# A change to a kernel

A Trainium2 kernel in raw Bass. Each change is traced through the code before it is run; then its result is given, and at the end why.

## The inputs

From the reference program:

~~~python
D_MODEL = 1024
BATCH = 1
SEQ = 256
DEPTH = 2
HEAD_DIM = 64
ROPE_DIM = HEAD_DIM // 4
ROPE_THETA = 500000.0
NORM_EPS = 1e-6
Q_BLOCK = 128
A_HEADS = D_MODEL // 128
A_WIDTH = A_HEADS * HEAD_DIM
A_PATTERNS = ((128, 1), (512, 4), (2048, 16))
B_WIDTH = D_MODEL - A_WIDTH
B_GROUP = 16
B_GROUPS = B_WIDTH // B_GROUP
B_STATE = 64
DT_MIN = 1e-3
DT_MAX = 1e-1
C_HEADS = D_MODEL // HEAD_DIM
C_NOPE = HEAD_DIM - ROPE_DIM
C_VDIM = HEAD_DIM
C_LATENT = D_MODEL // 4
IDX_HEADS = 8
IDX_DIM = 64
TOPK_MAX = 256
C_SPLITS = (C_HEADS * ROPE_DIM, C_HEADS * C_NOPE, C_LATENT, ROPE_DIM, IDX_HEADS * IDX_DIM, IDX_DIM)
C_IN = sum(C_SPLITS) + IDX_HEADS
FF_DENSE = ((8 * D_MODEL // 3 + 127) // 128) * 128
N_EXPERTS = 8
TOP_K_EXPERTS = 2
FF_EXPERT = 7 * D_MODEL // 2
kernel_name = 'hybrid_dilated_s5_dsa_moe_adaln'
~~~

The reference program's inputs, by name, type and shape:

~~~text
x: float32 [1, 256, 1024]
c: float32 [1, 1024]
w_ada: float32 [2, 1024, 6144]
b_ada: float32 [2, 6144]
g_mix: float32 [2, 1024]
g_ffn: float32 [2, 1024]
g_final: float32 [1024]
e_w_in: float32 [1, 1024, 2048]
e_w_out: float32 [1, 1024, 1024]
s5_a_re: float32 [1, 32, 64]
s5_a_im: float32 [1, 32, 64]
s5_log_dt: float32 [1, 32]
s5_b_re: float32 [1, 32, 64, 16]
s5_b_im: float32 [1, 32, 64, 16]
s5_c_re: float32 [1, 32, 16, 64]
s5_c_im: float32 [1, 32, 16, 64]
s5_d: float32 [1, 32, 16]
s5_w_glu: float32 [1, 512, 512]
s5_b_glu: float32 [1, 512]
ff_w_gate: float32 [1, 1024, 2816]
ff_w_up: float32 [1, 1024, 2816]
ff_w_down: float32 [1, 2816, 1024]
o_w_in: float32 [1, 1024, 1880]
o_w_out: float32 [1, 1024, 1024]
mla_g_kv: float32 [1, 256]
mla_w_uk: float32 [1, 256, 16, 48]
mla_w_uv: float32 [1, 256, 16, 64]
moe_w_router: float32 [1, 1024, 8]
moe_b_router: float32 [1, 8]
moe_w_gate: float32 [1, 8, 1024, 3584]
moe_w_up: float32 [1, 8, 1024, 3584]
moe_w_down: float32 [1, 8, 3584, 1024]
~~~

## The kernel

This version passes the check below. Parts that the changes do not touch are left out, as marked.

~~~python
import numpy as np
from contextlib import ExitStack
import concourse.bass as bass
from concourse import mybir
F32 = mybir.dt.float32
F32R = mybir.dt.float32r
U32 = mybir.dt.uint32
I32 = mybir.dt.int32
ALU = mybir.AluOpType
ACT = mybir.ActivationFunctionType
AX = mybir.AxisListType
P = 128
D = 1024
S = 256
NT = S // P
KD = D // P
EPS = 1e-6
HD = 64
ROPE = HD // 4
# ... lines 20 to 27 left out
LAT = D // 4
# ... lines 29 to 31 left out
FW = 512
# ... lines 33 to 35 left out
E = 8
# ... lines 37 to 39 left out
CHUNK, NB = 1024, 4
NCI = 4
NS0, NS1 = 5, 7
# ... lines 43 to 61 left out
C_HM = C_SIN + NT * HALF
# ... lines 63 to 90 left out
        self.nc, self.base, self.size = nc, base, size
# ... lines 92 to 102 left out
    def wait(self):
        if self.reg is None:
            self.eng.wait_ge(self.sem, self.n)
        else:
            self.eng.wait_ge(self.sem, self.reg * self.per + self.n)
# ... lines 108 to 114 left out
def trunk(nc, A, out):
    ctx = ExitStack()
    with ctx:
# ... lines 118 to 123 left out
        gate_row = sb("gate_row", [P, 2, D])
# ... lines 125 to 128 left out
        mod_a = sb("mod_a", [P, 2, KD])
        mod_b = sb("mod_b", [P, 2, KD])
        stat = sb("stat", [P, 32])
        eps = sb("eps", [P, 1])
# ... lines 133 to 139 left out
        AT_UT, AT_ADA, AT_WIDE, AT_WORK = 0, KD * S, KD * S + 6 * D, KD * S + 6 * D + 2 * SLOT
        WORK = 9600
        base = (nc.sbuf_base + 31) // 32 * 32
        arena = sb("arena", [P, AT_WORK + WORK])
        at = Places(nc, base, AT_WORK + WORK).at
        uT = at("uT", AT_UT, [P, KD, S])
# ... lines 146 to 149 left out
        w_hi = at("w_hi", AT_WIDE, [P, NB, CHUNK], F32R)
        w_lo = at("w_lo", AT_WIDE + NB * CHUNK, [P, NB, CHUNK], F32R)
        ps = [ctx.enter_context(nc.psum_tensor(f"ps{i}", [P, 512], F32)) for i in range(8)]
# ... lines 153 to 175 left out
        flat_uT = uT[:, :, :].rearrange("p a b -> p (a b)")
        rope_buf = work[:, WORK - 256:WORK].rearrange("p (a h d) -> p a h d", a=2, h=C_HEADS)
        W0 = Region(work, WORK - 256)
        hn = W0.take(NT, D)
# ... lines 180 to 188 left out
        WA = Region(ada, 6 * D)
# ... lines 190 to 193 left out
        catT = WA.take(KD, S)
# ... lines 195 to 224 left out
        x_in = sem("x_in")
# ... lines 226 to 236 left out
        late_in = sem("late_in")
        fill = [sem(f"slot{i}_filled") for i in range(NS1)]
        weights_used = sem("weights_used")
        ada_done = sem("ada_done")
        part_ready = sem("part_ready")
        hi_ready, lo_ready, chunk_done = sem("hi_ready"), sem("lo_ready"), sem("chunk_done")
        dve_steps, act_steps, pool_steps = sem("dve_steps"), sem("act_steps"), sem("pool_steps")
        c_ready = sem("c_ready")
        mod_summed = sem("mod_summed")
        mod_ready = sem("mod_ready")
        gate_ready = sem("gate_ready")
        h_ready = sem("h_ready")
        rms_ready = sem("rms_ready")
        hn_ready = sem("hn_ready")
        hnT_done = sem("hnT_done")
        uT_ready = sem("uT_ready")
        mix_out_done = sem("mix_out_done")
        out_stored = sem("out_stored")
        tables_ready = sem("tables_ready")
        y_final = sem("y_final")
# ... lines 257 to 268 left out
        router_done = sem("router_done")
# ... lines 270 to 279 left out
        x_hi_ready = sem("x_hi_ready")
        x_ready = sem("x_ready")
        midT_hi_ready = sem("midT_hi_ready")
        experts_done = sem("experts_done")
# ... lines 284 to 288 left out
        scatter_added = sem("scatter_added")
        eps_ready = sem("eps_ready")
        final_steps = sem("final_steps")
# ... lines 292 to 300 stand in the diff
        score = W1.take(KW)
        assert W1.at >= NT * D + 2 * KD * S
        x_hi = at("x_hi", AT_X, [P, KD, S], F32R)
        x_lo = at("x_lo", AT_X + KD * S, [P, KD, S], F32R)
        ckr = W1.take(NT, LAT + ROPE)
        q_i = W1.take(NT, IH, HD)
        k_iw = W1.take(NT, 2 * HD + IH)
        selneg = W1.take(KW)
# ... lines 309 to 315 stand in the diff
        v1 = WA1.take(NT, D)
        W2 = Region(work, WORK, NT * D + 2 * KD * S)
        mid = W2.take(NT, FW)
# ... lines 319 to 347 left out
        final_y = hn
# ... lines 349 to 366 left out
        n_item = [0]
        def item(srcs, k, n, user):
            s = n_item[0] % NS0
            n_item[0] += 1
            got = push(s, [(block_ap(s, k, n), kp(srcs))], user)
            return (block_ap(s, k, n), got)
        ada_items = []
        def ada_item(layer, sec, half):
            a = sec * D + half * 512
            got = item(w_ada[layer, :, a:a + 512], KD, 512, "ada")
            ada_items.append((got, (layer * 6 + sec) * KD + half * 4))
        def e_in_item(i):
            return item(A["e_w_in"][0, :, i * 512:(i + 1) * 512], KD, 512, "weights")
        HALVES = [(sec, half) for sec in (0, 1, 3, 4, 2, 5) for half in range(2)]
        for sec, half in HALVES[:4]:
# ... lines 382 to 385 left out
        for sec, half in HALVES[4:]:
            ada_item(0, sec, half)
        e_out = [item(A["e_w_out"][0, :, i * 512:(i + 1) * 512], KD, 512, "weights") for i in range(2)]
        def ff_pieces(kind, b, slot, n=FW):
            if kind in ("gate", "up"):
# ... lines 391 to 403 stand in the diff
        ff_chunks1 = users["split"]
        ff_chunk = {k: NCI * j for j, k in enumerate(FFK)}
        CB = 3 * NCI
# ... lines 407 to 413 left out
        for sec, half in HALVES[2:4]:
            ada_item(1, sec, half)
        o_cols = [(0, 256), (256, 384), (640, 384), (1024, 272), (1296, 512), (1808, 72)]
        o_in = [item(A["o_w_in"][0, :, a:a + n], KD, n, "split") for a, n in o_cols]
# ... lines 418 to 423 left out
        for sec, half in ((2, 0), (2, 1), (3, 0), (3, 1), (4, 0), (4, 1), (5, 0), (5, 1)):
            ada_item(1, sec, half)
        o_out = [item(A["o_w_out"][0, :, i * 512:(i + 1) * 512], KD, 512, "weights") for i in range(2)]
# ... lines 427 to 449 left out
        out_tok = out.rearrange("o (t p) d -> p (o t) d", p=P)
# ... lines 451 to 494 left out
        def _(sp):
# ... lines 496 to 530 left out
            def moe_load(m, e):
# ... lines 532 to 536 left out
                else:
                    src = A["moe_w_" + kind][0, bass.ds(e, 1), :, b * 512:(b + 1) * 512]
# ... lines 539 to 557 left out
            sp.wait_ge(tables_ready, 1)
            with sp.If(sp.value_load(job_tab[0:1, 2 * E:2 * E + 1], min_val=0, max_val=E) > 0):
                with sp.Fori(0, E) as e:
                    n_e = sp.value_load(job_tab[0:1, bass.ds(e, 1)], min_val=0, max_val=S)
                    with sp.If(n_e > OVER):
                        job = sp.value_load(job_tab[0:1, bass.ds(e + E, 1)], min_val=E, max_val=2 * E)
# ... lines 564 to 572 stand in the diff
            par = lambda i: s5_p[:, i, :]
            def mul(o, a, b):
                step.wait()
                return step(nc.gpsimd.tensor_tensor(o, a, b, ALU.mult))
            def add(o, a, b):
                step.wait()
# ... lines 579 to 635 left out
            pool.wait_ge(h_ready, 12)
            pool.dma_start(gate_row[:, 0, :], A["g_final"].unsqueeze(0).broadcast_to([P, D])).then_inc(late_in, 16)
        @block.tensor
        def _(pe):
            mm = nc.tensor.matmul
# ... lines 641 to 647 stand in the diff
                mm(o, xh, wl, start=False, stop=False)
                return mm(o, xl, wh, start=False, stop=stop)
            def tr(o, i):
                n = i.shape[0]
                return nc.tensor.transpose(o, i, ident[0:n, 0:n])
# ... lines 653 to 661 left out
            def matvec(i, bank):
                (ap, got), row = ada_items[i]
                arrived(got)
                for k in range(KD):
                    j = 32 * (k % 4)
                    w = mm(ps[bank][j:j + 32, :], c_col[:, k:k + 1].broadcast_to([P, 32]), ap[:, k, :],
                           start=k < 4, stop=False, tile_position=(0, j))
                    if k == 0:
                        release(w)
                for q in range(4):
                    j = 32 * q
                    w = mm(ps[bank][j:j + 32, q * P:(q + 1) * P], ident[0:BROWS, row + q:row + q + 1].broadcast_to([BROWS, 32]),
                           bias_rows[0:BROWS, :], start=False, stop=True, tile_position=(0, j))
                w.then_inc(ada_done, 1)
            def columns_of(i, part, bank, c):
                pe.wait_ge(part_ready, i + 1)
                for q in range(4):
                    w = mm(ps[bank][:, c + q:c + q + 1], part[:, q * P:(q + 1) * P], sel_col, start=True, stop=True)
                return w
# ... lines 681 to 712 stand in the diff
                for t in range(NT):
# ... lines 714 to 742 left out
            tr(ps[7][:, 0:n_rows], vec_rows[0:n_rows, :]).then_inc(rows_done, 1)
            pe.wait_ge(dt_in, 16)
            pe.wait_ge(eps_ready, 1)
            mm(ps[6][:, 0:G_S5], row_one, row_dt, start=True, stop=True).then_inc(dt_ready, 1)
            pe.wait_ge(cols_ready, 1)
            pe.wait_ge(bias_in, 16)
            pe.wait_ge(consts_in, 16)
# ... lines 750 to 756 stand in the diff
            matvec(3, 7)
            columns_of(2, parts0[:, 2, :], 4, 8)
            columns_of(3, parts0[:, 3, :], 4, 12).then_inc(mod_summed, 1)
            pe.wait_ge(part_ready, 4)
            s5_transposes()
            pe.wait_ge(uT_ready, 8)
            def s_proj(c):
                ap, got = e_in[3]
# ... lines 765 to 771 left out
            def qkv(s):
                i, t, k = s // 16, (s % 16) // 8, s % 8
                ap, got = e_in[i]
# ... lines 775 to 857 left out
            def glu():
                pe.wait_ge(y_ready, 4)
                ap, got = glu_w
# ... lines 861 to 867 left out
            for pair in range(A_HEADS // 2):
# ... lines 869 to 876 left out
                for hh in (a, a + 1):
# ... lines 878 to 880 left out
                    else:
                        pe.wait_ge(part_ready, 4 + hh)
# ... lines 883 to 911 stand in the diff
                    for j, k in enumerate(ks):
                        w = mm3(o, xh(k, t), xl(k, t), rhs(w_hi, c, j), rhs(w_lo, c, j),
                                first and j == 0, final and j == len(ks) - 1)
                w.then_inc(chunk_done, 1)
            def halves(n):
# ... lines 917 to 928 stand in the diff
                    for i in range(n // P):
                        w = tr(ps[2 + t][:, i * P:(i + 1) * P], mid[:, t, i * P:(i + 1) * P])
                    w.then_inc(midT_done, 1)
            def ff_down(q, u0, first):
                pe.wait_ge(midT_ready, u0 + 2)
                for c in range(NCI):
                    pe.wait_ge(lo_ready, q + c + 1)
# ... lines 936 to 941 left out
            def ff_down_last(q, u0):
                pe.wait_ge(midT_ready, u0 + 2)
                for c in range(NCI):
# ... lines 945 to 949 left out
                    w.then_inc(chunk_done, 1)
            def ff_block(i, first, n=FW):
# ... lines 952 to 954 left out
                rows(q, (0, 1), n, (0, 1))
                ff_T(u0)
# ... lines 957 to 988 stand in the diff
                for k in range(2):
                    w = tr(ps[4][:, k * S + t * P:k * S + (t + 1) * P], ckr[:, t, k * P:(k + 1) * P])
# ... lines 991 to 1058 left out
            for pair in range(C_HEADS // 2):
# ... lines 1060 to 1067 left out
                probsT(n)
                ada_step(pair)
# ... lines 1070 to 1086 stand in the diff
            mm(ps[5][:, E:2 * E], tri, member(1), start=True, stop=False)
            mm(ps[5][:, E:2 * E], ones, member(0), start=False, stop=True)
            mm(ps[5][:, 2 * E:3 * E], ones, member(0), start=True, stop=False)
            mm(ps[5][:, 2 * E:3 * E], ones, member(1), start=False, stop=True).then_inc(pos_done, 1)
# ... lines 1091 to 1105 left out
            def expert(job, g, gather_next):
                def unit(b):
                    return job * MB + (UF + b)
                def chunks(kind, b):
                    return job * CE + (moe_c0 + NCI * moe_at[kind, b])
                def project(kind, b, bank):
                    for c in range(NCI):
                        chunk_mm(chunks(kind, b) + c, c, [ps[bank][:, :]], eh, el, (2 * c, 2 * c + 1), halves(512), 512,
                                 c == 0, c == NCI - 1)
# ... lines 1115 to 1177 left out
        def _(act):
# ... lines 1179 to 1211 left out
            def pads():
                act.wait_ge(s5_in, 16 * 4)
                act.wait_ge(consts_in, 16)
                for i in range(2):
                    for g in range(2):
                        fn(c_pad[:, i, :, g * P_S5:(g + 1) * P_S5], c_in[:, i, :, :], ACT.Copy,
                           scale=cst[:, C_HM + g:C_HM + g + 1]).then_inc(s5_pads, 1)
# ... lines 1219 to 1224 left out
            def s5_weights():
                for i, (dst, scale) in enumerate(((s5_bT[:, 0], 1.0), (s5_bT[:, 1], 1.0), (s5_cT[:, 0], 1.0),
                                                  (s5_cT[:, 1], -1.0), (s5_cT[:, 2], -1.0))):
                    bank = ps[(5, 6, 7, 7, 4)[i]]
                    act.wait_ge(s5_padT, (1, 2, 3, 3, 4)[i])
                    fn(dst, bank[:, :].rearrange("p (t q) -> p t q", t=4), ACT.Copy, scale=scale).then_inc(s5_wT_ready, 1)
            def part_out(i, part, bank, summed=0):
                act.wait_ge(ada_done, i + 1)
                if summed:
                    act.wait_ge(mod_summed, summed)
                fn(part, ps[bank][:, :], ACT.Copy).then_inc(part_ready, 1)
# ... lines 1236 to 1267 stand in the diff
                w = w_hi[0:n, c, 0:src.free_size()]
                fn(w, src, ACT.Copy).then_inc(hi_ready, 1)
            def arrived(slot, value):
                act.wait_ge(fill[slot], value)
# ... lines 1272 to 1291 left out
            def probsT_out(n):
# ... lines 1293 to 1295 left out
                fn(pT[:, n % 2, :], ps[2 + n % 2][:, 0:KW], ACT.Copy).then_inc(pT_ready, 1)
            norm_stats(0)
            for i in range(2):
                part_out(i, parts0[:, i, :], 4 + i)
# ... lines 1300 to 1306 stand in the diff
                act.wait_ge(proj_done, 1 + i)
                fn(s_inT[:, 2 * i:2 * i + 2, :], ps[2 + i][:, :].rearrange("p (c s) -> p c s", c=2), ACT.Copy).then_inc(vs_ready, 1)
            for i in range(4):
                act.wait_ge(proj_done, i + 3)
                t, a = i % 2, (i // 2) * 512
                fn(heads(qk_tok[:, t, a:a + 512], 8)[:, :, ROPE:], heads(ps[i][:, :], 8)[:, :, ROPE:],
                   ACT.Copy).then_inc(nope_done, 1)
# ... lines 1314 to 1360 left out
            def midT_high(u0, w=FW):
                for t in range(NT):
                    act.wait_ge(midT_done, u0 + t + 1)
                    fn(mT_hi[:, t, 0:w // P, :], ps[2 + t][:, 0:w].rearrange("p (i t) -> p i t", t=P), ACT.Copy).then_inc(midT_hi_ready, 1)
            def ff_block(i, w=FW):
# ... lines 1366 to 1368 left out
                midT_high(i * NT)
                item_high(q + NCI, *v("down"), moe_chunk)
# ... lines 1371 to 1392 stand in the diff
                if j in (1, 2):
                    act.wait_ge(chunk_done, proj_end(j))
                    for t in range(NT):
                        fn(q_tok[:, t, 8 * j - 8:8 * j, ROPE:], heads(ps[2 * j + t][:, 0:384], 8), ACT.Copy).then_inc(nope_done, 1)
                if j == 3:
                    act.wait_ge(chunk_done, proj_end(j))
                    for t in range(NT):
                        fn(ckr[:, t, :], ps[6 + t][:, 0:LAT + ROPE], ACT.Copy).then_inc(nope_done, 1)
                if j == 4:
                    act.wait_ge(chunk_done, proj_end(j))
                    for t in range(NT):
                        fn(q_i[:, t, :, ROPE:], heads(ps[t][:, :], 8)[:, :, ROPE:], ACT.Copy).then_inc(nope_done, 1)
            for j in range(6):
                q, (slot, value, _) = o_in[j][1][2], o_in[j][1]
                chunk = ff_chunk_of(o_cols[j][1])
# ... lines 1408 to 1421 stand in the diff
                act.wait_ge(kv_done, i + 1)
                fn(kcat[:, t, 8 * half:8 * half + 8, ROPE:], heads(ps[4 + i][:, 0:384], 8), ACT.Copy).then_inc(kn_ready, 1)
            for i in range(2):
                act.wait_ge(idxT_done, i + 1)
                fn(qiT[:, 2 * i:2 * i + 2, :], ps[4 + i][:, :].rearrange("p (c s) -> p c s", c=2), ACT.Copy).then_inc(idxT_ready, 1)
# ... lines 1427 to 1438 left out
            for pair in range(C_HEADS // 2):
# ... lines 1440 to 1448 left out
                    exps(n + 2, True)
                    exps(n + 3, True)
# ... lines 1451 to 1458 stand in the diff
            UF = FB * NT
            def slots_in(g):
                for i in range(2):
                    act.wait_ge(gather_done, g * 2 + (i + 1))
                    for k in range(4 * i, 4 * i + 4):
                        w = fn(x_e[:, k, :], ps[6 + i][:, (k % 4) * P:(k % 4 + 1) * P], ACT.Identity, scale=mod_a[:, 1, k:k + 1],
                               bias=mod_b[:, 1, k:k + 1])
# ... lines 1466 to 1530 left out
        def _(dve):
# ... lines 1532 to 1534 left out
            def chained(ins):
                step(ins)
                step.wait()
            V.memset(row_one, 1.0)
            V.memset(eps[:, :], EPS).then_inc(eps_ready, 1)
            def columns(i, layer, summed, bank):
                dve.wait_ge(mod_summed, summed)
                m = ps[bank][:, 0:2 * KD].rearrange("p (a k) -> p a k", a=2)
                step(V.tensor_copy(mod_b[:, i, :], m[:, 0, :]))
                V.scalar_tensor_tensor(mod_a[:, i, :], m[:, 1, :], 1.0, g_col[:, 2 * i + layer, :], ALU.add,
                                       ALU.mult).then_inc(mod_ready, 1)
            def low(q, c, src, n=P):
                dve.wait_ge(hi_ready, q + 1)
                f = src.free_size()
                V.tensor_tensor(w_lo[0:n, c, 0:f], src, w_hi[0:n, c, 0:f].bitcast(F32), ALU.subtract).then_inc(lo_ready, 1)
# ... lines 1550 to 1575 stand in the diff
                step(V.tensor_tensor(a, x1, cos(t, n), ALU.mult))
                chained(V.tensor_tensor(b, x2, sin(t, n), ALU.mult))
# ... lines 1578 to 1580 left out
                V.tensor_tensor(dst[:, :, HALF:ROPE], a, b, ALU.add).then_inc(sem_, 1)
# ... lines 1582 to 1595 left out
            def weights_sum(n, l1):
# ... lines 1597 to 1599 left out
                if not l1:
                    for t in range(NT):
                        x = sm[:, q, KOFF[t]:KOFF[t] + KEYS[t]]
                        c = cst[:, C_CNT + KOFF[t]:C_CNT + KOFF[t] + KEYS[t]]
                        step(V.tensor_tensor_reduce(out=x, in0=x, in1=c, scale=1.0, scalar=0.0, op0=ALU.mult, op1=ALU.add,
# ... lines 1605 to 1623 stand in the diff
            chained(V.tensor_tensor(par(ANG), par(LI), par(DT), ALU.mult))
            V.tensor_scalar(par(KK), par(ANG), 1 / (2 * np.pi), ROUND, ALU.mult, ALU.add).then_inc(s5_x, 1)
# ... lines 1626 to 1640 left out
            def level(n):
# ... lines 1642 to 1650 left out
                chained(V.tensor_tensor(c1, c0, er, ALU.mult))
# ... lines 1652 to 1658 stand in the diff
                w = V.tensor_tensor(s1, s1, t, ALU.add)
# ... lines 1660 to 1670 left out
            for o, a, b, c, d, last_op in ((FR, NR, LR, AI, LI, ALU.add), (FI, AI, LR, NR, LI, ALU.subtract)):
# ... lines 1672 to 1677 left out
                else:
# ... lines 1679 to 1685 stand in the diff
                dve.wait_ge(nope_done, i + 1)
# ... lines 1687 to 1727 left out
            for pair in range(A_HEADS // 2):
# ... lines 1729 to 1734 left out
                for c in ((), (0, 1), (2, 3), ())[pair]:
                    t = hn.rearrange("p t d -> p (t d)")[:, c * S:(c + 1) * S]
                    dve.wait_ge(glu_exp, c + 1)
                    chained(V.tensor_scalar(t, t, 1.0, 3e38, ALU.add, ALU.min))
                    chained(V.reciprocal(t, t))
# ... lines 1740 to 1750 stand in the diff
                for t in range(NT):
# ... lines 1752 to 1770 left out
            mids((FB - 1) * NT, ff_last["down"][2], FL)
# ... lines 1772 to 1780 stand in the diff
                if j == 0:
                    for t in range(NT):
                        dve.wait_ge(chunk_done, proj_end(0))
# ... lines 1784 to 1790 left out
            for j in range(6):
                q, slot = o_in[j][1][2], o_in[j][1][0]
                chunk = ff_chunk_of(o_cols[j][1])
# ... lines 1794 to 1806 stand in the diff
                kk = k_iw[:, t, :]
# ... lines 1808 to 1811 left out
                step.wait()
# ... lines 1813 to 1854 left out
            for pair in range(C_HEADS // 2):
# ... lines 1856 to 1858 left out
                if pair + 1 < C_HEADS // 2:
                    mask_max(n + 2, selneg)
# ... lines 1861 to 1871 stand in the diff
            step(V.memset(possel[:, :, E:E + 1], -1.0))
            step(V.memset(comb[:, :, E:E + 1], 0.0))
            step.wait()
            for t in range(NT):
                step(V.max(top[:, t, :], lg[:, t, :]))
            step.wait()
# ... lines 1878 to 1992 left out
            def scattered(job, t, half, bank):
                dve.wait_ge(scatter_done, job * 4 + (2 * t + half + 1))
                y = h[:, t, half * 512:(half + 1) * 512]
                V.tensor_tensor(y, y, ps[bank][:, :], ALU.add).then_inc(scatter_added, 1)
# ... lines 1997 to 2018 left out
            n_jobs = n_over + E
            for half in range(2):
# ... lines 2021 to 2037 stand in the diff
        "s5_log_dt", "s5_b_re", "s5_b_im", "s5_c_re", "s5_c_im", "s5_d", "s5_w_glu", "s5_b_glu",
# ... lines 2039 to 2056 left out
~~~

## The check

Each version is built for the chip and then run in the instruction-level simulator with its race detector on. The run must end, and the outputs must be finite and agree with the reference within bounds. A version can fail by a data race, a semaphore race, a deadlock, NaN or inf, wrong values, a read of memory that it has not written, or a refusal by the build. The simulator fills memory that was never written with NaN and refuses most reads of bytes that still belong to an earlier tile.

## Change 1, to the kernel above

~~~diff
--- before.py
+++ after.py
@@ -292,9 +292,9 @@
         stat_ready = sem("stat_ready")
         W1 = Region(work, WORK - 256)
         q_tok = W1.take(NT, C_HEADS, HD)
-        ctxT = q_tok.rearrange("p t h d -> p (t h d)").rearrange("p (k s) -> p k s", k=KD)
         AT_X = AT_WORK + W1.at
         kcat = W1.take(NT, C_HEADS, HD)
+        ctxT = kcat.rearrange("p t h d -> p (t h d)").rearrange("p (k s) -> p k s", k=KD)
         ckvT = W1.take(2, S)
         qiT = W1.take(4, S)
         kiT = W1.take(S)
@@ -309,7 +309,7 @@
         kr_t = W1.take(ROPE)
         top8 = W1.take(NT, 8)
         parts1 = ada[:, 0:4 * 512].rearrange("p (i n) -> p i n", i=4)
-        parts2 = kcat.rearrange("p t h d -> p (t h d)")[:, 0:2 * 512].rearrange("p (i n) -> p i n", i=2)
+        parts2 = q_tok.rearrange("p t h d -> p (t h d)")[:, 0:2 * 512].rearrange("p (i n) -> p i n", i=2)
         WA1 = Region(ada, 6 * D)
         qT1 = WA1.take(8, S)
         kT1 = WA1.take(8, S)
@@ -391,13 +391,14 @@
                 return [(block_ap(slot, KD, n), kp(A["ff_w_" + kind][0])[:, :, bass.ds(b * FW, n)])]
             return [(block_ap(slot, n // P, D), kp(A["ff_w_down"][0, bass.ds(b * FW, n), :]))]
         FFK = ("gate", "down", "up")
-        ff_slot = {k: (n_item[0] + j) % NS0 for j, k in enumerate(("gate", "up", "down"))}
-        n_item[0] += 3
+        ff_slot = {k: (n_item[0] + j) % NS0 for k, j in (("gate", 0), ("up", 1), ("down", 3))}
+        n_item[0] += 2
         def ff_static(kinds, b, n=FW):
             return {k: push(ff_slot[k], ff_pieces(k, b, ff_slot[k], n), "split") for k in kinds}
         ff_first = ff_static(("gate", "up"), 0)
-        for sec, half in HALVES[:2]:
-            ada_item(1, sec, half)
+        ada_item(1, *HALVES[0])
+        n_item[0] += 1
+        ada_item(1, *HALVES[1])
         static_before = list(stream)
         ff_fill1 = {k: fills[ff_slot[k]] for k in FFK}
         ff_last1 = {k: last[ff_slot[k]] for k in FFK}
@@ -564,9 +565,10 @@
                         for m in range(NI):
                             moe_wait(m, job)
                             moe_load(m, e)
-            sp.wait_ge(y_final, 2)
-            sp.dma_start(out_tok, final_y).then_inc(out_stored, 16)
-            sp.wait_ge(out_stored, 16)
+            for t in range(NT):
+                sp.wait_ge(y_final, t + 1)
+                sp.dma_start(out_tok[:, t, :], final_y[:, t, :]).then_inc(out_stored, 16)
+            sp.wait_ge(out_stored, 16 * NT)
         @block.gpsimd
         def _(pool):
             step = Steps(pool, pool_steps)
@@ -641,7 +643,7 @@
             pending = [False]
             def release(w):
                 if pending[0]:
-                    w.then_inc(weights_used, 1)
+                    w.then_inc(weights_used, int(pending[0]))
                     pending[0] = False
             def mm3(o, xh, xl, wh, wl, start, stop):
                 mm(o, xh, wh, start=start, stop=False)
@@ -681,32 +683,22 @@
             def gate_of(i, part, bank):
                 pe.wait_ge(part_ready, i + 1)
                 mm(ps[bank][:, :], sel_col.broadcast_to([P, P]), part, start=True, stop=True).then_inc(mod_summed, 1)
-            def norm(n):
+            def norm(n, t, base=0):
+                pe.wait_ge(hn_ready, NT * n + t + 1)
+                for k in range(KD):
+                    w = tr(ps[base + 2 * t + k // 4][:, (k % 4) * P:(k % 4 + 1) * P], hn[:, t, k * P:(k + 1) * P])
+                    if k % 4 == 3:
+                        w.then_inc(hnT_done, 1)
+            def norm_first():
                 for t in range(NT):
-                    pe.wait_ge(hn_ready, NT * n + t + 1)
+                    pe.wait_ge(hn_ready, t + 1)
                     for k in range(KD):
                         c = (k % 2) * S + t * P
                         w = tr(ps[k // 2][:, c:c + P], hn[:, t, k * P:(k + 1) * P])
-                        if t == 0 and k == 0:
-                            release(w)
                         if t == NT - 1 and k % 2:
                             w.then_inc(hnT_done, 1)
             def arrived(got):
                 pe.wait_ge(fill[got[0]], got[1])
-            def project(w_item, n, banks, xT, waits=(), last_sem=None):
-                ap, got = w_item
-                arrived(got)
-                for t in range(NT):
-                    if waits:
-                        pe.wait_ge(*waits[t])
-                    for k in range(KD):
-                        w = mm(ps[banks[t]][:, 0:n], xT[:, k, t * P:(t + 1) * P], ap[:, k, 0:n],
-                               start=k == 0, stop=k == KD - 1)
-                        if t == 0 and k == 0 and pending[0]:
-                            w.then_inc(weights_used, 1)
-                            pending[0] = False
-                    w.then_inc(last_sem, 1)
-                pending[0] = True
             def scores_pair(n, qT_, kT_, pair, first=False):
                 if not first:
                     pe.wait_ge(max_ready, n)
@@ -750,7 +742,7 @@
             matvec(0, 4)
             matvec(1, 5)
             columns_of(0, parts0[:, 0, :], 4, 0)
-            norm(0)
+            norm_first()
             pe.wait_ge(s5_dt, 1)
             matvec(2, 6)
             columns_of(1, parts0[:, 1, :], 4, 4)
@@ -883,29 +875,33 @@
                     matvec(4 + hh, 6)
                     if hh == a and pair:
                         ada_step(a - 1)
-            def e_out_part(n, ks):
+            def e_out_part(n, t, ks):
                 ap, got = e_out[n]
                 arrived(got)
-                for t in range(NT):
-                    for k in ks:
-                        w = mm(ps[2 * n + t][:, :], catT[:, k, t * P:(t + 1) * P], ap[:, k, :], start=k == 4, stop=k == 3)
-                        if t == 0 and k == ks[0]:
-                            release(w)
-                    if 3 in ks:
-                        w.then_inc(mix_out_done, 1)
+                for k in ks:
+                    w = mm(ps[2 * n + t][:, :], catT[:, k, t * P:(t + 1) * P], ap[:, k, :], start=k == 4, stop=k == 3)
+                    if k == ks[0]:
+                        release(w)
+                if 3 in ks:
+                    w.then_inc(mix_out_done, 1)
             ada_step(A_HEADS - 2)
             pe.wait_ge(max_ready, A_HEADS)
             pe.wait_ge(glu_ready, 4)
-            e_out_part(0, (4, 5, 6, 7))
+            for t in range(NT):
+                e_out_part(0, t, (4, 5, 6, 7))
             weigh_pair(A_HEADS - 2, v_tok, A_HEADS // 2 - 1, 0)
             ada_step(A_HEADS - 1)
-            e_out_part(1, (4, 5, 6, 7))
+            for t in range(NT):
+                e_out_part(1, t, (4, 5, 6, 7))
             pe.wait_ge(cat_ready, 4)
-            e_out_part(0, (0, 1, 2, 3))
-            pending[0] = True
-            e_out_part(1, (0, 1, 2, 3))
-            pending[0] = True
-            norm(1)
+            pe.wait_ge(gate_ready, 4)
+            e_out_part(0, 0, (0, 1, 2, 3))
+            e_out_part(1, 0, (0, 1, 2, 3))
+            e_out_part(0, 1, (0, 1, 2, 3))
+            norm(1, 0, 4)
+            e_out_part(1, 1, (0, 1, 2, 3))
+            pending[0] = 2
+            matvec(12, 2)
             def chunk_mm(q, c, outs, xh, xl, ks, rhs, n, first, final, signal=True):
                 pe.wait_ge(lo_ready, q + 1)
                 for t, o in enumerate(outs):
@@ -917,12 +913,21 @@
                 return lambda buf, c, j: buf[:, c, j * n:(j + 1) * n]
             xh = lambda k, t: x_hi[:, k, t * P:(t + 1) * P]
             xl = lambda k, t: x_lo[:, k, t * P:(t + 1) * P]
-            def rows(q, banks, n, chunks, norm_n=None):
+            def rows(q, banks, n, chunks):
                 for c in chunks:
-                    if norm_n is not None:
-                        pe.wait_ge(x_ready, KD * norm_n + 2 * c + 2)
                     chunk_mm(q + c, c, [ps[i][:, 0:n] for i in banks], xh, xl, (2 * c, 2 * c + 1), halves(n), n,
                              c == 0, c == NCI - 1)
+            def rows_of(q, bank, n, t, norm_n):
+                for c in range(NCI):
+                    pe.wait_ge(lo_ready, q + c + 1)
+                    if c % 2 == 0:
+                        pe.wait_ge(x_ready, 4 * (norm_n - 1) + 2 * t + c // 2 + 1)
+                    for j in range(2):
+                        k = 2 * c + j
+                        w = mm3(ps[bank][:, 0:n], xh(k, t), xl(k, t), halves(n)(w_hi, c, j), halves(n)(w_lo, c, j),
+                                k == 0, k == KD - 1)
+                    if t == NT - 1:
+                        w.then_inc(chunk_done, 1)
             def ff_T(u0, n=FW):
                 for t in range(NT):
                     pe.wait_ge(mid_ready, u0 + t + 1)
@@ -957,32 +962,40 @@
                 rows(q, (0, 1), n, (2, 3))
                 ff_down(q + NCI, u0, first)
                 rows(q + 2 * NCI, (2, 3), n, range(NCI))
-            rows(ff_first["gate"][2], (0, 1), FW, range(NCI), 0)
+            rows_of(ff_first["gate"][2], 0, FW, 0, 1)
+            norm(1, 1, 4)
+            rows_of(ff_first["gate"][2], 1, FW, 1, 1)
+            matvec(13, 6)
+            pe.wait_ge(part_ready, 13)
             rows(ff_first["up"][2], (2, 3), FW, range(NCI))
+            pe.wait_ge(part_ready, 14)
             ff_block(0, True)
             with pe.Fori(1, FB - 2) as i:
                 ff_block(i, False)
             ff_block(FB - 2, False, FL)
             pe.wait_ge(silu_done, FB * NT)
-            matvec(12, 0)
-            matvec(13, 1)
+            matvec(14, 0)
+            matvec(15, 1)
             ff_T((FB - 1) * NT, FL)
             ff_down_last(ff_last["down"][2], (FB - 1) * NT)
-            pe.wait_ge(part_ready, 14)
-            matvec(14, 0)
-            matvec(15, 1)
-            pe.wait_ge(h_ready, 8)
+            pe.wait_ge(part_ready, 16)
             for i in range(4):
-                w = columns_of(12 + i, parts1[:, i, :], 4, 4 * i)
+                w = columns_of(12 + i, parts1[:, i, :], 2, 4 * i)
             w.then_inc(mod_summed, 1)
-            norm(2)
-            pe.wait_ge(mod_ready, 3)
+            norm(2, 0, 4)
+            norm(2, 1, 4)
             for j, banks in enumerate(((0, 1), (2, 3), (4, 5), (6, 7), (0, 1), (2, 3))):
                 if j == 4:
                     pe.wait_ge(rope_done, 6)
                 if j == 5:
                     pe.wait_ge(nope_done, 6)
-                rows(o_in[j][1][2], banks, o_cols[j][1], range(NCI), 1 if j == 0 else None)
+                if j == 0:
+                    for t in range(NT):
+                        rows_of(o_in[0][1][2], banks[t], o_cols[0][1], t, 2)
+                else:
+                    if j == 1:
+                        pe.wait_ge(mod_ready, 3)
+                    rows(o_in[j][1][2], banks, o_cols[j][1], range(NCI))
             pe.wait_ge(nope_done, 8)
             for t in range(NT):
                 pe.wait_ge(ckv_ready, t + 1)
@@ -1070,17 +1083,30 @@
                 probsT(n + 1)
             weigh_pair(A_HEADS + C_HEADS - 2, v1, C_HEADS // 2 - 1, 4)
             pe.wait_ge(cat_ready, 12)
-            for n in range(2):
-                project(o_out[n], 512, (4 + 2 * n, 5 + 2 * n), ctxT, (), mix_out_done)
-            norm(3)
-            pe.wait_ge(uT_ready, 32)
-            pe.wait_ge(late_in, 16 * 2)
-            for t in range(NT):
+            def o_out_part(n, t):
+                ap, got = o_out[n]
+                arrived(got)
+                for k in range(KD):
+                    w = mm(ps[4 + 2 * n + t][:, :], ctxT[:, k, t * P:(t + 1) * P], ap[:, k, :], start=k == 0, stop=k == KD - 1)
+                w.then_inc(mix_out_done, 1)
+            def router(t):
+                pe.wait_ge(uT_ready, 40 + KD * (t + 1))
                 for k in range(KD):
                     w = mm(ps[4][:, t * E:(t + 1) * E], uT[:, k, t * P:(t + 1) * P], w_r[:, k, :],
                            start=k == 0, stop=k == KD - 1)
                     release(w)
-            w.then_inc(router_done, 1)
+                return w
+            pe.wait_ge(gate_ready, 6)
+            o_out_part(0, 0)
+            o_out_part(1, 0)
+            o_out_part(0, 1)
+            norm(3, 0)
+            o_out_part(1, 1)
+            pending[0] = 2
+            norm(3, 1)
+            pe.wait_ge(late_in, 16 * 2)
+            router(0)
+            router(1).then_inc(router_done, 1)
             pe.wait_ge(member_ready, 1)
             member = lambda t: rt[:, t, 16:24]
             mm(ps[5][:, 0:E], tri, member(0), start=True, stop=True)
@@ -1236,32 +1262,42 @@
             def gate_out(row, half, bank, summed):
                 act.wait_ge(mod_summed, summed)
                 fn(gate_row[:, row, half * 512:(half + 1) * 512], ps[bank][:, :], ACT.Copy).then_inc(gate_ready, 1)
-            def rms(src, junk, width, n):
+            def rms(src, junk, width, t):
+                step(fn(junk, src, ACT.Square, accum_out=stat[:, t:t + 1]))
+                step.wait()
+                fn(stat[:, 2 + t:3 + t], stat[:, t:t + 1], ACT.Sqrt, bias=eps[:, 0:1], scale=1.0 / width).then_inc(rms_ready, 1)
+            def roots():
+                fn(stat[:, 30:31], eps[:, 0:1], ACT.Sqrt)
+            def norm_stats(n):
                 for t in range(NT):
-                    w = fn(junk(t), src(t), ACT.Square, accum_out=stat[:, t:t + 1])
-                    step(w)
-                step.wait()
-                fn(stat[:, 2:4], stat[:, 0:2], ACT.Sqrt, bias=eps[:, 0:1], scale=1.0 / width).then_inc(rms_ready, 1)
-            def norm_stats(n):
-                if n == 0:
-                    act.wait_ge(x_in, 16)
-                elif n < 4:
-                    act.wait_ge(h_ready, 4 * n)
-                else:
-                    act.wait_ge(experts_done, 1)
-                act.wait_ge(eps_ready, 1)
-                rms(lambda t: h[:, t, :], lambda t: hn[:, t, :], D, n)
-            def norm_out(n):
+                    if n == 0:
+                        act.wait_ge(x_in, 16)
+                    elif n < 4:
+                        act.wait_ge(h_ready, 4 * (n - 1) + 2 * t + 2)
+                    else:
+                        act.wait_ge(experts_done, t + 1)
+                    if n:
+                        act.wait_ge(hn_ready, NT * n - NT + t + 1)
+                    rms(h[:, t, :], hn[:, t, :], D, t)
+            def norm_first_out():
+                act.wait_ge(mod_ready, 1)
+                for k in (0, 1, 4, 5):
+                    act.wait_ge(hnT_done, k // 2 + 1)
+                    fn(uT[:, k, :], ps[k // 2][:, (k % 2) * S:(k % 2 + 1) * S], ACT.Identity, scale=mod_a[:, 0, k:k + 1],
+                       bias=mod_b[:, 0, k:k + 1]).then_inc(uT_ready, 1)
+            def norm_out(n, t, base=0):
                 m = n % 2
                 act.wait_ge(mod_ready, n + 1)
-                for k in (0, 1, 4, 5):
-                    act.wait_ge(hnT_done, 4 * n + k // 2 + 1)
-                    fn(uT[:, k, :], ps[k // 2][:, (k % 2) * S:(k % 2 + 1) * S], ACT.Identity, scale=mod_a[:, m, k:k + 1],
-                       bias=mod_b[:, m, k:k + 1]).then_inc(uT_ready, 1)
-            def norm_hi(n):
-                for k in range(KD):
-                    act.wait_ge(uT_ready, KD * n + k + 1)
-                    fn(x_hi[:, k, :], uT[:, k, :], ACT.Copy).then_inc(x_hi_ready, 1)
+                act.wait_ge(hnT_done, 4 * n + 2 * t + 1)
+                for k in range(4):
+                    fn(uT[:, k, t * P:(t + 1) * P], ps[base + 2 * t][:, k * P:(k + 1) * P], ACT.Identity,
+                       scale=mod_a[:, m, k:k + 1], bias=mod_b[:, m, k:k + 1]).then_inc(uT_ready, 1)
+            def norm_hi(n, t):
+                norm_out(n, t, 4)
+                act.wait_ge(uT_ready, KD * (2 * n + t))
+                for half in range(2):
+                    ks, ts = slice(4 * half, 4 * half + 4), slice(t * P, (t + 1) * P)
+                    fn(x_hi[:, ks, ts], uT[:, ks, ts], ACT.Copy).then_inc(x_hi_ready, 1)
             def high(q, c, src, n=P):
                 if not isinstance(q, int) or q >= NB:
                     act.wait_ge(chunk_done, q + 1 - NB)
@@ -1300,7 +1336,7 @@
             pads()
             for i in range(2, 4):
                 part_out(i, parts0[:, i, :], 4 + i)
-            norm_out(0)
+            norm_first_out()
             s5_weights()
             act.wait_ge(s5_pads, 8)
             for i in range(2):
@@ -1371,22 +1407,26 @@
                 act.wait_ge(chunk_done, q + NCI)
                 silus(i * NT + NT, w)
                 item_high(q + 2 * NCI, *v("up"), ff_chunk_of(w))
-            norm_stats(1)
-            act.wait_ge(h_ready, 4)
             item_high(ff_first["gate"][2], *ff_first["gate"][:2], ff_chunk_of(FW))
-            norm_hi(1)
+            roots()
+            for t in range(NT):
+                act.wait_ge(h_ready, 2 * t + 2)
+                rms(h[:, t, :], hn[:, t, :], D, t)
+                if t:
+                    part_out(12, parts1[:, 0, :], 2)
+                norm_hi(1, t)
+            part_out(13, parts1[:, 1, :], 6)
             item_high(ff_first["up"][2], *ff_first["up"][:2], ff_chunk_of(FW))
             act.wait_ge(chunk_done, NCI)
             silus(0)
             with act.Fori(0, FB - 2) as i:
                 ff_block(i)
             ff_block(FB - 2, FL)
-            part_out(12, parts1[:, 0, :], 0)
-            part_out(13, parts1[:, 1, :], 1)
+            part_out(14, parts1[:, 2, :], 0)
+            part_out(15, parts1[:, 3, :], 1)
             midT_high((FB - 1) * NT, FL)
             item_high(ff_last["down"][2], *ff_last["down"][:2], ff_half_chunk)
-            part_out(14, parts1[:, 2, :], 0)
-            part_out(15, parts1[:, 3, :], 1)
+            roots()
             norm_stats(2)
             proj_end = lambda j: o_in[j][1][2] + NCI
             def evac(j):
@@ -1408,14 +1448,15 @@
                 item_high(q, slot, value, chunk, (0, 1))
                 if j == 0:
                     item_high(q, slot, value, chunk, (2, 3))
-                    norm_hi(2)
+                    for t in range(NT):
+                        norm_hi(2, t)
                 else:
                     evac(j - 1)
                     item_high(q, slot, value, chunk, (2, 3))
             act.wait_ge(nope_done, 10)
-            act.wait_ge(x_ready, 2 * KD)
-            rms(lambda t: ckr[:, t, 0:LAT], lambda t: flat_uT[:, t * LAT:(t + 1) * LAT], LAT, 0)
-            step.wait()
+            act.wait_ge(x_ready, KD)
+            for t in range(NT):
+                rms(ckr[:, t, 0:LAT], flat_uT[:, t * LAT:(t + 1) * LAT], LAT, t)
             act.wait_ge(chunk_done, proj_end(5))
             for i in range(4):
                 t, half = i // 2, i % 2
@@ -1451,8 +1492,11 @@
                 if pair:
                     head_out(n - 1, ctxT, pair - 1)
             head_out(A_HEADS + C_HEADS - 1, ctxT, C_HEADS // 2 - 1)
-            norm_stats(3)
-            norm_out(3)
+            roots()
+            for t in range(NT):
+                act.wait_ge(h_ready, 8 + 2 * t + 2)
+                rms(h[:, t, :], hn[:, t, :], D, t)
+                norm_out(3, t)
             act.wait_ge(gap_ready, 1)
             fn(rt[:, :, 40:41], rt[:, :, 41:42], ACT.Exp).then_inc(gap_exp, 1)
             fn(stat[:, 30:31], eps[:, 0:1], ACT.Silu)
@@ -1550,26 +1594,29 @@
             def item_low(q, slot, chunk, chunks=range(NCI)):
                 for c in chunks:
                     low(q + c, c, *chunk(slot, c))
-            def norm_scale(n, count):
+            def rstd(t, count):
                 dve.wait_ge(rms_ready, count)
-                chained(V.reciprocal(stat[:, 4:6], stat[:, 2:4]))
-                for t in range(NT):
-                    V.tensor_scalar(hn[:, t, :], h[:, t, :], stat[:, 4 + t:5 + t], None, ALU.mult).then_inc(hn_ready, 1)
-            def norm_out(n):
+                return V.reciprocal(stat[:, 4 + t:5 + t], stat[:, 2 + t:3 + t])
+            def norm_scale(n, t, count):
+                chained(rstd(t, count))
+                V.tensor_scalar(hn[:, t, :], h[:, t, :], stat[:, 4 + t:5 + t], None, ALU.mult).then_inc(hn_ready, 1)
+            def norm_first_out():
+                for k in (2, 3, 6, 7):
+                    dve.wait_ge(hnT_done, k // 2 + 1)
+                    V.tensor_scalar(uT[:, k, :], ps[k // 2][:, (k % 2) * S:(k % 2 + 1) * S], mod_a[:, 0, k:k + 1],
+                                    mod_b[:, 0, k:k + 1], ALU.mult, ALU.add).then_inc(uT_ready, 1)
+            def norm_out(n, t, base=0):
                 m = n % 2
-                for k in (2, 3, 6, 7):
-                    dve.wait_ge(hnT_done, 4 * n + k // 2 + 1)
-                    V.tensor_scalar(uT[:, k, :], ps[k // 2][:, (k % 2) * S:(k % 2 + 1) * S], mod_a[:, m, k:k + 1], mod_b[:, m, k:k + 1],
-                                    ALU.mult, ALU.add).then_inc(uT_ready, 1)
-            def norm_split(n):
-                m = n % 2
-                for k in range(KD):
-                    dve.wait_ge(hnT_done, 4 * n + k // 2 + 1)
-                    V.tensor_scalar(uT[:, k, :], ps[k // 2][:, (k % 2) * S:(k % 2 + 1) * S], mod_a[:, m, k:k + 1],
-                                    mod_b[:, m, k:k + 1], ALU.mult, ALU.add).then_inc(uT_ready, 1)
-                for k in range(KD):
-                    dve.wait_ge(x_hi_ready, KD * (n - 1) + k + 1)
-                    V.tensor_tensor(x_lo[:, k, :], uT[:, k, :], x_hi[:, k, :].bitcast(F32), ALU.subtract).then_inc(x_ready, 1)
+                dve.wait_ge(hnT_done, 4 * n + 2 * t + 2)
+                for k in range(4, KD):
+                    V.tensor_scalar(uT[:, k, t * P:(t + 1) * P], ps[base + 2 * t + 1][:, (k - 4) * P:(k - 3) * P],
+                                    mod_a[:, m, k:k + 1], mod_b[:, m, k:k + 1], ALU.mult, ALU.add).then_inc(uT_ready, 1)
+            def norm_split(n, t):
+                norm_out(n, t, 4)
+                for half in range(2):
+                    dve.wait_ge(x_hi_ready, 4 * (n - 1) + 2 * t + half + 1)
+                    ks, ts = slice(4 * half, 4 * half + 4), slice(t * P, (t + 1) * P)
+                    V.tensor_tensor(x_lo[:, ks, ts], uT[:, ks, ts], x_hi[:, ks, ts].bitcast(F32), ALU.subtract).then_inc(x_ready, 1)
             def rope(dst, src, t, n, sem_):
                 x1, x2 = src[:, :, 0:HALF], src[:, :, HALF:ROPE]
                 a, b = rope_buf[:, 0, 0:n, :], rope_buf[:, 1, 0:n, :]
@@ -1605,19 +1652,15 @@
                                                     accum_out=den[:, t:t + 1]))
                     step.wait()
                 V.reciprocal(rden, den).then_inc(rden_ready, 1)
-            def residual(gates, m, base, in0=None, bank=4):
+            def residual(t, gates, m, banks, base=None):
                 dve.wait_ge(gate_ready, gates)
-                for i in range(4):
-                    n, t = i // 2, i % 2
-                    if in0 is None:
-                        dve.wait_ge(mix_out_done, base + i + 1)
-                        y = ps[bank + 2 * n + t][:, :]
-                    else:
-                        y = in0(n, t)
-                    tmp = flat_uT[:, i * 512:(i + 1) * 512]
-                    chained(V.tensor_tensor(tmp, y, gate_row[:, m, n * 512:(n + 1) * 512], ALU.mult))
+                for n in range(2):
+                    if base is not None:
+                        dve.wait_ge(mix_out_done, base + 2 * t + n + 1)
+                    y = ps[banks[n]][:, :]
+                    chained(V.tensor_tensor(y, y, gate_row[:, m, n * 512:(n + 1) * 512], ALU.mult))
                     x = h[:, t, n * 512:(n + 1) * 512]
-                    V.tensor_tensor(x, x, tmp, ALU.add).then_inc(h_ready, 1)
+                    V.tensor_tensor(x, x, y, ALU.add).then_inc(h_ready, 1)
             dve.wait_ge(cols_ready, 1)
             dve.wait_ge(s5_dt, 1)
             step(V.tensor_tensor(par(X1), par(LR), par(DT), ALU.mult))
@@ -1652,7 +1695,7 @@
                 if n == NLEV - 1:
                     columns(0, 0, 1, 4)
                     dve.wait_ge(mod_ready, 1)
-                    norm_out(0)
+                    norm_first_out()
                 chained(V.tensor_tensor(c1, c1, t, ALU.subtract))
                 step(V.tensor_tensor(t, c0, ei, ALU.mult))
                 chained(V.tensor_tensor(s1, s0, er, ALU.mult))
@@ -1679,7 +1722,8 @@
                     w.then_inc(f_ready, 1)
             for n in range(3, 5):
                 level(n)
-            norm_scale(0, 1)
+            for t in range(NT):
+                norm_scale(0, t, t + 1)
             for n in range(5, NLEV):
                 level(n)
             def rope0(i):
@@ -1740,11 +1784,13 @@
                     V.tensor_tensor(catT[:, 4 + c, :], t, s5_y[:, c, :], ALU.mult).then_inc(glu_ready, 1)
                 if pair == 2:
                     columns(1, 0, 5, 7)
-            residual(4, 0, 0, None, 0)
-            norm_scale(1, 2)
-            dve.wait_ge(mod_ready, 2)
             item_low(ff_first["gate"][2], ff_first["gate"][0], ff_chunk_of(FW))
-            norm_split(1)
+            for t in range(NT):
+                residual(t, 4, 0, (t, 2 + t), 0)
+                dve.wait_ge(h_ready, 2 * t + 2)
+                norm_scale(1, t, 3 + t)
+                dve.wait_ge(mod_ready, 2)
+                norm_split(1, t)
             item_low(ff_first["up"][2], ff_first["up"][0], ff_chunk_of(FW))
             def mids(u0, q, w=FW):
                 dve.wait_ge(chunk_done, q)
@@ -1772,9 +1818,12 @@
             midT_low((FB - 1) * NT, FL)
             item_low(ff_last["down"][2], ff_last["down"][0], ff_half_chunk)
             dve.wait_ge(chunk_done, ff_last["down"][2] + NCI)
-            residual(4, 1, 0, lambda n, t: ps[4 + 2 * t + n][:, :])
-            columns(0, 1, 10, 4)
-            norm_scale(2, 3)
+            for t in range(NT):
+                residual(t, 4, 1, (4 + 2 * t, 5 + 2 * t))
+            for t in range(NT):
+                dve.wait_ge(h_ready, 4 + 2 * t + 2)
+                norm_scale(2, t, 5 + t)
+            columns(0, 1, 10, 2)
             dve.wait_ge(mod_ready, 3)
             proj_end = lambda j: o_in[j][1][2] + NCI
             def rope_out(j):
@@ -1794,13 +1843,13 @@
                 item_low(q, slot, chunk, (0, 1))
                 if j == 0:
                     item_low(q, slot, chunk, (2, 3))
-                    norm_split(2)
+                    for t in range(NT):
+                        norm_split(2, t)
                 else:
                     rope_out(j - 1)
                     item_low(q, slot, chunk, (2, 3))
-            dve.wait_ge(rms_ready, 4)
-            chained(V.reciprocal(stat[:, 4:6], stat[:, 2:4]))
-            for t in range(NT):
+            for t in range(NT):
+                chained(rstd(t, 7 + t))
                 V.tensor_scalar(ckr[:, t, 0:LAT], ckr[:, t, 0:LAT], stat[:, 4 + t:5 + t], None, ALU.mult).then_inc(ckv_ready, 1)
             for t in range(NT):
                 dve.wait_ge(chunk_done, proj_end(5))
@@ -1861,11 +1910,12 @@
                     mask_max(n + 3, selneg)
                 if pair == 6:
                     columns(1, 1, 16, 7)
-            residual(6, 0, 4)
-            norm_scale(3, 5)
-            dve.wait_ge(late_in, 16 * 2)
-            dve.wait_ge(mod_ready, 4)
-            norm_out(3)
+            for t in range(NT):
+                residual(t, 6, 0, (4 + t, 6 + t), 4)
+                dve.wait_ge(h_ready, 8 + 2 * t + 2)
+                norm_scale(3, t, 9 + t)
+                dve.wait_ge(mod_ready, 4)
+                norm_out(3, t)
             dve.wait_ge(router_done, 1)
             for t in range(NT):
                 step(V.tensor_tensor(lg[:, t, :], ps[4][:, t * E:(t + 1) * E], b_r[:, :], ALU.add))
@@ -2021,17 +2071,15 @@
                 y_out(n_jobs, half)
             for half in range(2):
                 y_low(n_jobs, half)
-            for half in range(2):
-                scattered(n_jobs, 0, half, 6 + half)
-            for half in range(2):
-                scattered(n_jobs, 1, half, 4 + half)
-            dve.wait_ge(scatter_added, n_jobs * 4 + 4)
-            V.memset(eps[:, :], EPS).then_inc(experts_done, 1)
-            dve.wait_ge(rms_ready, 6)
-            V.reciprocal(stat[:, 4:6], stat[:, 2:4]).then_inc(stat_ready, 1)
-            dve.wait_ge(stat_ready, 1)
+            for t in range(NT):
+                for half in range(2):
+                    scattered(n_jobs, t, half, (6, 4)[t] + half)
+                dve.wait_ge(scatter_added, n_jobs * 4 + 2 * t + 2)
+                V.memset(eps[:, :], EPS).then_inc(experts_done, 1)
             dve.wait_ge(late_in, 16 * 3)
             for t in range(NT):
+                rstd(t, 11 + t).then_inc(stat_ready, 1)
+                dve.wait_ge(stat_ready, t + 1)
                 V.scalar_tensor_tensor(final_y[:, t, :], h[:, t, :], stat[:, 4 + t:5 + t], gate_row[:, 0, :],
                                        ALU.mult, ALU.mult).then_inc(y_final, 1)
 _INS = ["x", "c", "w_ada", "b_ada", "g_mix", "g_ffn", "g_final", "e_w_in", "e_w_out", "s5_a_re", "s5_a_im",
~~~

### Trace

1. Hunks in order.
- `ctxT` moves from `q_tok` to `kcat`; `parts2` goes the other way.
- `ff_slot["down"]` takes offset 3, and the first of the two early `ada_item(1, ...)` loads gets a new slot.
- SP stores `final_y` per token tile, waiting for 32 on `out_stored`.
- PE: `release` may add 2; `norm` goes per tile with a bank base; `norm_first`, per-tile `e_out_part`, `rows_of`, early `matvec(12, 2)` and `matvec(13, 6)`, `columns_of` into bank 2, `o_out_part`, `router`.
- ACT: `rms`, `norm_stats`, `norm_out`, `norm_hi` go per tile; `roots` is new; `act.wait_ge(eps_ready, 1)` leaves `norm_stats`.
- DVE: `rstd`, `norm_scale`, `norm_out`, `norm_split`, `residual` go per tile; `residual` multiplies in place in PSUM; the tail raises `experts_done` once per tile, each time from a memset of `eps`.

2. Slots. Let `e_out` hold a and a+1 (mod 5). Gate is a+2, up a+3, down a+5 = a. `n_item` rises by 2, so the first ada item takes a+4; the extra 1 skips a, and the second takes a+6 = a+1. Does `matvec(12, 2)` wait for a slot that only it frees? Its weights sit in a+4, not in an `e_out` slot; `pending[0] = 2` then returns both `e_out` slots on its first matmul. No cycle is visible there.

3. Mixer output banks. `e_out_part(n, t)` writes bank 2n+t, so tile 0 owns 0 and 2, tile 1 owns 1 and 3. `mix_out_done` rises in the order (0,0), (1,0), (0,1), (1,1); `residual` waits `base + 2 * t + n + 1` = 1, 2, 3, 4, the same order. `norm(1, 0, 4)` uses banks 4 and 5 after PE's `gate_ready, 4`. Can `matvec(12, 2)` overwrite bank 2 under DVE? `norm(1, 0, 4)` first waited `hn_ready` 3, raised after `dve.wait_ge(h_ready, 2)`, hence after both tile 0 products were added. Closed. `rows_of` into bank 1 comes after `norm(1, 1, 4)` with `hn_ready` 4, so bank 1 is free too.

4. Bank 6 and `parts1`. `matvec(13, 6)` follows `rows_of` for t=1, whose last wait is `x_ready` = 0+2+1+1 = 4, so both evacuations of banks 6 and 7 are over. `part_out(12, ...)` writes the front of `ada`, which also holds the `catT` region; ACT reaches it after `h_ready` 4, which needs all four `mix_out_done`. The `up` rows into banks 2 and 3 wait `part_ready` 13; `ff_block` waits 14. These close.

5. In-place residual: `V.tensor_tensor(y, y, gate_row..., ALU.mult)` has one PSUM input and an fp32 PSUM output. The Trainium skill's PSUM page allows VectorE one PSUM tensor input and 4-byte writes. `chained` waits before the add. Legal and ordered.

6. Counts. `hnT_done`: four per norm; norm 3 tile 0 waits 13 on ACT and 14 on DVE. `uT_ready`: 8 from the first norm, 16 each from norms 1 and 2, so 40; `router` waits 48 and 56. Could ACT's tile 1 increments satisfy 48? ACT needs `h_ready` 12 first, which DVE raises after its tile 0 `norm_out`. `x_ready`: 4 per norm, 8 before the latent rms reuses `flat_uT`. `rms_ready`: 1-2, 3-4, 5-6, latent 7-8, 9-10, final 11-12, as `rstd` asks. All agree.

7. Norm 2 and norm 3 banks. `norm(2, t, 4)` waits `hn_ready` 5, set after both FF residuals on banks 4 to 7. `columns_of` writes bank 2, and the j=1 rows there wait `mod_ready` 3. `o_out_part` uses banks 4+2n+t, `norm(3, t)` banks 0 to 3, and `router` reuses bank 4 after `hn_ready` 8. Closed.

8. `ctxT`/`parts2` exchange: both source buffers are transposed before the pair loop in the usual dataflow, but the transpose lines are left out, so nothing is charged here.

9. `eps` at the start. The only writer shown first is `V.memset(eps[:, :], EPS).then_inc(eps_ready, 1)` on DVE. ACT's `norm_stats(0)` reads `bias=eps[:, 0:1]`; its wait is now `x_in` only. Does another ACT wait cover the memset? Lines 1179 to 1211 are left out and could hold one. Left open; without one it is an unordered read.

10. `eps` at the end. DVE runs, for t=0, two `scattered`, a wait on `scatter_added` at `n_jobs * 4 + 2`, then `V.memset(eps[:, :], EPS).then_inc(experts_done, 1)`. For t=1 it runs two more `scattered`, waits for +4, and writes `eps` again. ACT's `norm_stats` for the final norm waits `experts_done` 1, then `hn_ready` 7, already met since norm 3 brought it to 8. It squares `h[:, 0, :]`, then runs Sqrt with `bias=eps[:, 0:1]` and only then raises `rms_ready` to 11.

11. Does anything hold the second memset behind that Sqrt? Between the two memsets DVE waits only `scatter_done`, which PE's scatter matmuls raise, and `scatter_added`, which DVE raises itself. Neither depends on ACT's final tile 0 statistics. The first DVE wait on those is `rstd(0, 11)`, after both memsets. Conversely, ACT's tile 0 Sqrt does not wait for `experts_done` 2. So DVE writes `eps` while ACT may be reading it. The old tail wrote `eps` once, before the only signal that released ACT, and had no second write. The bytes written are equal, but the accesses still have no order. The Trainium overview page states that the engines run in parallel and synchronize only through semaphores, so queue position gives nothing here.

12. Would timing separate them? ACT runs a 1024-wide Square, a step wait and then Sqrt; DVE meanwhile runs two 512-wide PSUM adds and the memset. The spans are similar and no semaphore separates them. `h` is safe: ACT reads tile 0 while DVE adds to tile 1. `final_y` is `hn`: tile 0 is written after `rms_ready` 11, and tile 1's Square touches only tile 1.

13. Output stores: each waits its own `y_final` count, and the closing wait asks for the full 32, so sharing `out_stored` does no harm.

14. Ranking: the repeated `eps` memset against ACT's tile 0 Sqrt is unordered on every schedule by the printed lines. The dropped `eps_ready` wait is a possible earlier fault of the same kind. Values would stay right, since the constant is the same. The forecast is a data race on `eps`.

Verdict before the run: it fails with a data race (chance of passing: 10 in 100).

### Result

The version failed with a data race.

~~~text
RaceCondition: Single-core race (core 0)
WRITE(eps) without proper synchronization with prior op READ(eps) which is Activation instruction #1322, but this WRITE is only synchronized with Activation instructions through #1320.
Prior Instruction I-6726 : ACT Activation wait:S[act_steps]>=11 out=[dt.float32@stat_set+2:[[32, 128], [1, 1]]] in=[dt.float32@stat_set:[[32, 128], [1, 1]], dt.float32@eps_set:[[1, 128], [1, 1]], 0.0009765625, 0] func=ActivationFunctionType.Sqrt  update:S[rms_ready]++1
Current Instruction I-9120 : DVE Memset wait:S[scatter_added]>=R[DVE_tmp_9115] out=[dt.float32@eps_set:[[1, 128], [1, 1]]] mode=Const constant=897988541  update:S[experts_done]++1
~~~

## Why change 1 failed

Another version passed the same check. Against the failing version:

~~~diff
--- before.py
+++ after.py
@@ -2075,7 +2075,7 @@
                 for half in range(2):
                     scattered(n_jobs, t, half, (6, 4)[t] + half)
                 dve.wait_ge(scatter_added, n_jobs * 4 + 2 * t + 2)
-                V.memset(eps[:, :], EPS).then_inc(experts_done, 1)
+                V.memset(stat[:, 31:32], 0.0).then_inc(experts_done, 1)
             dve.wait_ge(late_in, 16 * 3)
             for t in range(NT):
                 rstd(t, 11 + t).then_inc(stat_ready, 1)
~~~

The pair in the message is most likely the tile 0 Sqrt of the last norm and the second `eps` memset. The read writes `stat_set+2` with scale 0.0009765625 = 1/1024, so it is a `D`-wide tile 0 `rms`. Counting one `step` per `rms` in the printed lines, `act_steps` 11 is the first `rms` after norms 0 to 2, the latent norm and norm 3 (10 steps).

At t=0, `V.memset(eps[:, :], EPS).then_inc(experts_done, 1)` releases `act.wait_ge(experts_done, t + 1)`, and ACT squares the tile and reads `bias=eps[:, 0:1]`. DVE meanwhile waits only on `scatter_done` and `scatter_added`, then writes `eps` again for t=1. Its first wait on that Sqrt is `rstd(0, 11)`, after both memsets. The earlier passing kernel's tail wrote `eps` once, and that write itself released the final ACT read.

The repair moves both signal memsets to `stat[:, 31:32]`, so no late `eps` write remains: a cure. The deciding rule, in the overview skill page, is that engines are ordered only through semaphores. By the code, `EPS` overwrites identical `EPS`, so altered data on a chip is unlikely; only the checker objects. This was not run on a chip.

The trace in hindsight. Steps 10 and 11 decided it: the second memset and ACT's first final Sqrt have no order, which fits the message. Step 7 is false in "`norm(2, t, 4)` waits `hn_ready` 5": tile 1 waits NT * 2 + 1 + 1 = 6; its conclusion on banks 4 to 7 stands. Step 4 is loose in "whose last wait is `x_ready`": a `lo_ready` wait for c=3 follows that last `x_ready` wait, and its conclusion stands too. Step 9's doubt about the dropped `eps_ready` wait is not borne out in the passing version, which ran without a race report; the covering wait is in left-out lines, and the simulator pass does not settle a chip. Step 8 rested on left-out transposes ("usual dataflow").

To carry over. When a one-time signal carried by a memset is split into one per tile, check whether the later memset rewrites a buffer that the consumer released by the first signal is already reading.
